# Expert dispatch buffer in DRAM: preparation of the per-expert token rows before the scatter, and the semaphore counts that go with it

A Trainium2 kernel in raw Bass, reviewed for correctness before it was run.

## The reference

~~~python
import math
import jax
import jax.numpy as jnp
from jax import lax
import numpy as np
D_MODEL = 1024
BATCH = 1
SEQ = 1024
DEPTH = 1
DEC_BATCH = 8
DEC_SEQ = 4
PAST_LEN = 8192
PAGE_SIZE = 128
DN_HEADS = 8
DN_HEAD_DIM = 64
DN_WIDTH = DN_HEADS * DN_HEAD_DIM
QKV_DIM = 3 * DN_WIDTH
CONV_W = 4
DN_CHUNK = 64
S5_GROUP_CH = 16
S5_WIDTH = D_MODEL // 2
S5_GROUPS = S5_WIDTH // S5_GROUP_CH
S5_STATE = 64
IN_COLS = QKV_DIM + DN_WIDTH + 2 * DN_HEADS + S5_WIDTH + 2 * D_MODEL
MOE_GROUPS = 4
EXPERTS_PER_GROUP = 8
N_EXPERTS = MOE_GROUPS * EXPERTS_PER_GROUP
TOP_K = 2
EXPERT_FF = 256
RMS_EPS = 1e-6
L2_EPS = 1e-6
kernel_name = 'hybrid_gdn_s5_hmoe_step'
def _rmsnorm(x, w):
    xf = x.astype(jnp.float32)
    y = xf * lax.rsqrt(jnp.mean(xf * xf, axis=-1, keepdims=True) + RMS_EPS)
    return (y * w.astype(jnp.float32)).astype(x.dtype)
def _l2norm(x):
    xf = x.astype(jnp.float32)
    return xf * lax.rsqrt(jnp.sum(xf * xf, axis=-1, keepdims=True) + L2_EPS)
def _causal_conv(x, buf, w):
    t = x.shape[1]
    xp = jnp.concatenate([buf.astype(x.dtype), x], axis=1)
    out = sum(xp[:, i:i + t] * w[i] for i in range(CONV_W))
    return jax.nn.silu(out), xp[:, t:]
def _gated_delta(q, k, v, g, beta, s0):
    bsz, t, nh, dk = q.shape
    dv = v.shape[-1]
    c = min(DN_CHUNK, t)
    pad = (-t) % c
    if pad:
        pw = ((0, 0), (0, pad), (0, 0))
        q = jnp.pad(q, pw + ((0, 0),))
        k = jnp.pad(k, pw + ((0, 0),))
        v = jnp.pad(v, pw + ((0, 0),))
        g = jnp.pad(g, pw)
        beta = jnp.pad(beta, pw)
    n = (t + pad) // c
    def chunks(a):
        a = a.reshape((bsz, n, c, nh) + a.shape[3:])
        return jnp.moveaxis(a, 3, 1)
    q, k, v, g, beta = map(chunks, (q, k, v, g, beta))
    q = q * (dk ** -0.5)
    gc = jnp.cumsum(g, axis=-1)
    causal = jnp.tril(jnp.ones((c, c), dtype=bool))
    strict = jnp.tril(jnp.ones((c, c), dtype=bool), k=-1)
    diff = gc[..., :, None] - gc[..., None, :]
    decay = jnp.where(causal, jnp.exp(jnp.where(causal, diff, 0.0)), 0.0)
    kb = k * beta[..., None]
    a_mat = jnp.where(strict, jnp.einsum('bhncd,bhnsd->bhncs', kb, k) * decay, 0.0)
    eye = jnp.eye(c, dtype=jnp.float32)
    rhs = jnp.concatenate([v * beta[..., None], kb * jnp.exp(gc)[..., None]], axis=-1)
    sol = lax.linalg.triangular_solve(a_mat + eye, rhs, left_side=True, lower=True, unit_diagonal=True)
    u_val, w_k = sol[..., :dv], sol[..., dv:]
    qk = jnp.einsum('bhncd,bhnsd->bhncs', q, k) * decay
    q_dec = q * jnp.exp(gc)[..., None]
    k_dec = k * jnp.exp(gc[..., -1:] - gc)[..., None]
    d_last = jnp.exp(gc[..., -1])
    def step(s, inp):
        u_c, w_c, qk_c, qd_c, kd_c, dl_c = inp
        v_new = u_c - jnp.einsum('bhcd,bhde->bhce', w_c, s)
        o_c = jnp.einsum('bhcd,bhde->bhce', qd_c, s) + jnp.einsum('bhcs,bhse->bhce', qk_c, v_new)
        s = s * dl_c[..., None, None] + jnp.einsum('bhcd,bhce->bhde', kd_c, v_new)
        return s, o_c
    xs = tuple(jnp.moveaxis(a, 2, 0) for a in (u_val, w_k, qk, q_dec, k_dec, d_last))
    s_fin, o = lax.scan(step, s0, xs)
    o = jnp.transpose(o, (1, 0, 3, 2, 4)).reshape(bsz, n * c, nh, dv)[:, :t]
    return o, s_fin
def _s5(u, h0_re, h0_im, lam_re, lam_im, log_step, b_re, b_im, c_re, c_im, s5_d):
    bsz, t, _ = u.shape
    uf = u.astype(jnp.float32)
    ug = uf.reshape(bsz, t, S5_GROUPS, S5_GROUP_CH)
    lr, li = lam_re.astype(jnp.float32), lam_im.astype(jnp.float32)
    dt = jnp.exp(log_step.astype(jnp.float32))[:, None]
    mag = jnp.exp(lr * dt)
    ab_re, ab_im = mag * jnp.cos(li * dt), mag * jnp.sin(li * dt)
    den = lr * lr + li * li
    nr, ni = ab_re - 1.0, ab_im
    f_re = (nr * lr + ni * li) / den
    f_im = (ni * lr - nr * li) / den
    bu_re = jnp.einsum('btgc,gpc->btgp', ug, b_re.astype(jnp.float32))
    bu_im = jnp.einsum('btgc,gpc->btgp', ug, b_im.astype(jnp.float32))
    x_re = f_re * bu_re - f_im * bu_im
    x_im = f_re * bu_im + f_im * bu_re
    hr0, hi0 = h0_re.astype(jnp.float32), h0_im.astype(jnp.float32)
    x_re = x_re.at[:, 0].add(ab_re * hr0 - ab_im * hi0)
    x_im = x_im.at[:, 0].add(ab_re * hi0 + ab_im * hr0)
    a_re = jnp.broadcast_to(ab_re, x_re.shape)
    a_im = jnp.broadcast_to(ab_im, x_im.shape)
    def combine(e1, e2):
        a1r, a1i, b1r, b1i = e1
        a2r, a2i, b2r, b2i = e2
        return (a2r * a1r - a2i * a1i, a2r * a1i + a2i * a1r,
                a2r * b1r - a2i * b1i + b2r, a2r * b1i + a2i * b1r + b2i)
    _, _, h_re, h_im = lax.associative_scan(combine, (a_re, a_im, x_re, x_im), axis=1)
    y = (jnp.einsum('btgp,gcp->btgc', h_re, c_re.astype(jnp.float32))
         - jnp.einsum('btgp,gcp->btgc', h_im, c_im.astype(jnp.float32)))
    y = y.reshape(bsz, t, S5_WIDTH) + s5_d.astype(jnp.float32) * uf
    return y, h_re[:, -1], h_im[:, -1]
def _hier_moe(h, w_rc, w_rf, w_eu, w_ed):
    bsz, t, d = h.shape
    tok = h.reshape(bsz * t, d)
    pc = jax.nn.softmax((tok @ w_rc).astype(jnp.float32), axis=-1)
    g_sel = jnp.argmax(pc, axis=-1)
    p_sel = jnp.max(pc, axis=-1)
    fine = (tok @ w_rf).astype(jnp.float32).reshape(-1, MOE_GROUPS, EXPERTS_PER_GROUP)
    fine_sel = jnp.sum(fine * jax.nn.one_hot(g_sel, MOE_GROUPS, dtype=jnp.float32)[:, :, None], axis=1)
    pf = jax.nn.softmax(fine_sel, axis=-1)
    top_w, top_i = lax.top_k(pf, TOP_K)
    top_w = top_w / jnp.sum(top_w, axis=-1, keepdims=True) * p_sel[:, None]
    expert_idx = g_sel[:, None] * EXPERTS_PER_GROUP + top_i
    combine_w = jnp.sum(jax.nn.one_hot(expert_idx, N_EXPERTS, dtype=jnp.float32) * top_w[..., None], axis=1)
    combine_w = combine_w.astype(h.dtype)
    out = jnp.zeros_like(tok)
    for gi in range(MOE_GROUPS):
        sl = slice(gi * EXPERTS_PER_GROUP, (gi + 1) * EXPERTS_PER_GROUP)
        hu = jnp.einsum('nd,edf->nef', tok, w_eu[sl])
        gate, up = hu[..., :EXPERT_FF], hu[..., EXPERT_FF:]
        act = jax.nn.silu(gate) * up * combine_w[:, sl, None]
        out = out + jnp.einsum('nef,efd->nd', act, w_ed[sl])
    return out.reshape(bsz, t, d)
def _block(x, state, p):
    (norm_mix_w, w_in, conv_w, a_log, dt_bias, head_norm_w, w_a_up,
     lam_re, lam_im, log_step, b_re, b_im, c_re, c_im, s5_d, w_glu, w_b_up, w_o,
     norm_ffn_w, w_rc, w_rf, w_eu, w_ed) = p
    conv_buf, s_delta, h_re, h_im = state
    bsz, t, _ = x.shape
    h = _rmsnorm(x, norm_mix_w)
    proj = h @ w_in
    cuts = [int(i) for i in np.cumsum([QKV_DIM, DN_WIDTH, DN_HEADS, DN_HEADS, S5_WIDTH, D_MODEL])]
    qkv, z, a, b, u, gate_a, gate_b = jnp.split(proj, cuts, axis=-1)
    qkv, conv_new = _causal_conv(qkv, conv_buf, conv_w)
    q, k, v = jnp.split(qkv, 3, axis=-1)
    shp = (bsz, t, DN_HEADS, DN_HEAD_DIM)
    q = _l2norm(q.reshape(shp))
    k = _l2norm(k.reshape(shp))
    v = v.reshape(shp).astype(jnp.float32)
    g = -jnp.exp(a_log.astype(jnp.float32)) * jax.nn.softplus(a.astype(jnp.float32) + dt_bias.astype(jnp.float32))
    beta = jax.nn.sigmoid(b.astype(jnp.float32))
    o, s_new = _gated_delta(q, k, v, g, beta, s_delta.astype(jnp.float32))
    o = _rmsnorm(o, head_norm_w) * jax.nn.silu(z.reshape(shp).astype(jnp.float32))
    y_a = o.reshape(bsz, t, DN_WIDTH).astype(x.dtype) @ w_a_up
    ys, hr_new, hi_new = _s5(u, h_re, h_im, lam_re, lam_im, log_step, b_re, b_im, c_re, c_im, s5_d)
    ys = jax.nn.gelu(ys).astype(x.dtype)
    ys = ys * jax.nn.sigmoid(ys @ w_glu)
    y_b = ys @ w_b_up
    mixed = (jax.nn.sigmoid(gate_a) * y_a + jax.nn.sigmoid(gate_b) * y_b) @ w_o
    x = x + mixed
    x = x + _hier_moe(_rmsnorm(x, norm_ffn_w), w_rc, w_rf, w_eu, w_ed)
    return x, (conv_new, s_new, hr_new, hi_new)
def setup_inputs(seed: int = 0) -> dict:
    key = jax.random.key(seed)
    ks = jax.random.split(key, 48)
    cnt = [0]
    f32 = jnp.float32
    def nk():
        cnt[0] += 1
        return ks[cnt[0] - 1]
    def nrm(shape, scale):
        return jax.random.normal(nk(), shape, f32) * scale
    def unif(shape, lo, hi):
        return jax.random.uniform(nk(), shape, f32, lo, hi)
    L = DEPTH
    x_prompt = nrm((BATCH, SEQ, D_MODEL), 1.0)
    x_sample = nrm((DEC_BATCH, DEC_SEQ, D_MODEL), 1.0)
    state_conv = nrm((L, DEC_BATCH, CONV_W - 1, QKV_DIM), 1.0)
    state_delta = nrm((L, DEC_BATCH, DN_HEADS, DN_HEAD_DIM, DN_HEAD_DIM), 0.1)
    state_ssm_re = nrm((L, DEC_BATCH, S5_GROUPS, S5_STATE), 0.1)
    state_ssm_im = nrm((L, DEC_BATCH, S5_GROUPS, S5_STATE), 0.1)
    norm_mix_w = 1.0 + nrm((L, D_MODEL), 0.02)
    w_in = nrm((L, D_MODEL, IN_COLS), D_MODEL ** -0.5)
    conv_w = nrm((L, CONV_W, QKV_DIM), CONV_W ** -0.5)
    a_log = jnp.log(unif((L, DN_HEADS), 1.0, 16.0))
    dt0 = jnp.exp(unif((L, DN_HEADS), math.log(1e-3), math.log(1e-1)))
    dt_bias = dt0 + jnp.log(-jnp.expm1(-dt0))
    head_norm_w = 1.0 + nrm((L, DN_HEAD_DIM), 0.02)
    w_a_up = nrm((L, DN_WIDTH, D_MODEL), DN_WIDTH ** -0.5)
    s5_lambda_re = -0.5 + nrm((L, S5_GROUPS, S5_STATE), 0.01)
    s5_lambda_im = jnp.pi * jnp.arange(S5_STATE, dtype=f32) + nrm((L, S5_GROUPS, S5_STATE), 0.01)
    s5_log_step = unif((L, S5_GROUPS), math.log(1e-3), math.log(1e-1))
    s5_b_re = nrm((L, S5_GROUPS, S5_STATE, S5_GROUP_CH), (2 * S5_GROUP_CH) ** -0.5)
    s5_b_im = nrm((L, S5_GROUPS, S5_STATE, S5_GROUP_CH), (2 * S5_GROUP_CH) ** -0.5)
    s5_c_re = nrm((L, S5_GROUPS, S5_GROUP_CH, S5_STATE), S5_STATE ** -0.5)
    s5_c_im = nrm((L, S5_GROUPS, S5_GROUP_CH, S5_STATE), S5_STATE ** -0.5)
    s5_d = nrm((L, S5_WIDTH), 1.0)
    w_glu = nrm((L, S5_WIDTH, S5_WIDTH), S5_WIDTH ** -0.5)
    w_b_up = nrm((L, S5_WIDTH, D_MODEL), S5_WIDTH ** -0.5)
    w_o = nrm((L, D_MODEL, D_MODEL), D_MODEL ** -0.5)
    norm_ffn_w = 1.0 + nrm((L, D_MODEL), 0.02)
    w_router_coarse = nrm((L, D_MODEL, MOE_GROUPS), D_MODEL ** -0.5)
    w_router_fine = nrm((L, D_MODEL, MOE_GROUPS * EXPERTS_PER_GROUP), D_MODEL ** -0.5)
    w_expert_up = nrm((L, N_EXPERTS, D_MODEL, 2 * EXPERT_FF), D_MODEL ** -0.5)
    w_expert_down = nrm((L, N_EXPERTS, EXPERT_FF, D_MODEL), EXPERT_FF ** -0.5)
    norm_final_w = 1.0 + nrm((D_MODEL,), 0.02)
    return {'x_prompt': x_prompt, 'x_sample': x_sample, 'state_conv': state_conv,
            'state_delta': state_delta, 'state_ssm_re': state_ssm_re, 'state_ssm_im': state_ssm_im,
            'norm_mix_w': norm_mix_w, 'w_in': w_in, 'conv_w': conv_w, 'a_log': a_log,
            'dt_bias': dt_bias, 'head_norm_w': head_norm_w, 'w_a_up': w_a_up,
            's5_lambda_re': s5_lambda_re, 's5_lambda_im': s5_lambda_im, 's5_log_step': s5_log_step,
            's5_b_re': s5_b_re, 's5_b_im': s5_b_im, 's5_c_re': s5_c_re, 's5_c_im': s5_c_im,
            's5_d': s5_d, 'w_glu': w_glu, 'w_b_up': w_b_up, 'w_o': w_o, 'norm_ffn_w': norm_ffn_w,
            'w_router_coarse': w_router_coarse, 'w_router_fine': w_router_fine,
            'w_expert_up': w_expert_up, 'w_expert_down': w_expert_down, 'norm_final_w': norm_final_w}
def reference(x_prompt, x_sample, state_conv, state_delta, state_ssm_re, state_ssm_im,
              norm_mix_w, w_in, conv_w, a_log, dt_bias, head_norm_w, w_a_up,
              s5_lambda_re, s5_lambda_im, s5_log_step, s5_b_re, s5_b_im, s5_c_re, s5_c_im,
              s5_d, w_glu, w_b_up, w_o, norm_ffn_w, w_router_coarse, w_router_fine,
              w_expert_up, w_expert_down, norm_final_w):
    bp = x_prompt.shape[0]
    xp, xs = x_prompt, x_sample
    conv_p, delta_p, ssr_p, ssi_p = [], [], [], []
    conv_s, delta_s, ssr_s, ssi_s = [], [], [], []
    for l in range(DEPTH):
        params = (norm_mix_w[l], w_in[l], conv_w[l], a_log[l], dt_bias[l], head_norm_w[l], w_a_up[l],
                  s5_lambda_re[l], s5_lambda_im[l], s5_log_step[l], s5_b_re[l], s5_b_im[l],
                  s5_c_re[l], s5_c_im[l], s5_d[l], w_glu[l], w_b_up[l], w_o[l], norm_ffn_w[l],
                  w_router_coarse[l], w_router_fine[l], w_expert_up[l], w_expert_down[l])
        zero_state = (jnp.zeros((bp, CONV_W - 1, QKV_DIM), x_prompt.dtype),
                      jnp.zeros((bp, DN_HEADS, DN_HEAD_DIM, DN_HEAD_DIM), jnp.float32),
                      jnp.zeros((bp, S5_GROUPS, S5_STATE), jnp.float32),
                      jnp.zeros((bp, S5_GROUPS, S5_STATE), jnp.float32))
        xp, st_p = _block(xp, zero_state, params)
        xs, st_s = _block(xs, (state_conv[l], state_delta[l], state_ssm_re[l], state_ssm_im[l]), params)
        conv_p.append(st_p[0]); delta_p.append(st_p[1]); ssr_p.append(st_p[2]); ssi_p.append(st_p[3])
        conv_s.append(st_s[0]); delta_s.append(st_s[1]); ssr_s.append(st_s[2]); ssi_s.append(st_s[3])
    y_prompt = _rmsnorm(xp, norm_final_w)
    y_sample = _rmsnorm(xs, norm_final_w)
    return (y_prompt, y_sample,
            jnp.stack(conv_p), jnp.stack(delta_p), jnp.stack(ssr_p), jnp.stack(ssi_p),
            jnp.stack(conv_s), jnp.stack(delta_s), jnp.stack(ssr_s), jnp.stack(ssi_s))
_drawn_inputs = setup_inputs
def setup_inputs(seed=0):
    import zlib
    import numpy as np
    out = dict(_drawn_inputs(seed))
    spreads = {}
    factors = {}
    for name, (base, spread) in spreads.items():
        noise = np.random.default_rng([zlib.crc32(name.encode()), seed]).standard_normal(out[name].shape)
        drawn = base * np.exp(spread * noise) if base else spread * noise
        out[name] = jnp.asarray(drawn.astype(out[name].dtype))
    for name, factor in factors.items():
        out[name] = (out[name] * factor).astype(out[name].dtype)
    return out
~~~

## The kernel before

This version passed the check below.

Parts that the change does not touch are left out, as marked.

~~~python
from contextlib import ExitStack
import concourse.bass as bass
from concourse import mybir
F32 = mybir.dt.float32
I32 = mybir.dt.int32
ALU = mybir.AluOpType
ACT = mybir.ActivationFunctionType
AX = mybir.AxisListType.X
D = 1024
SEQ = 1024
NB, TS = 8, 4
NS = NB * TS
NT = SEQ + NS
KD = D // 128
TT_ = (NT + 127) // 128
H, DH = 8, 64
HP = H // 2
C = 64
NC_ = SEQ // C
HC = C // 2
DN = H * DH
QKV = 3 * DN
NF = QKV // 128
G, P5, GC = 32, 64, 16
GA = G // 2
SW = G * GC
L = 8
K5 = SEQ // L
KS = K5 + NB
NG, EG = 4, 8
E = NG * EG
FF = 256
EPS = 1e-6
NTILE = (2 * NT + E * 127) // 128
TGROUP = 4
CONV_ROWS = 4 * 12
NBK = 3
TBK = NT // NBK
KB0 = TBK // L
ARENA = 50020
NEG = -1e4
PI = 3.14159265358979
MAGIC = 12582912.0
# ... lines 44 to 50 left out
def hybrid_step(nc, x_p, x_s, st_conv, st_delta, st_re, st_im, norm_mix, w_in, conv_w, a_log, dt_bias, head_norm,
# ... lines 52 to 55 left out
    with ctx:
        def sb(name, shape, dt=F32):
            return ctx.enter_context(nc.sbuf_tensor(name, shape, dt))
        def dram(name, shape, dt=F32):
            return nc.dram_tensor(name, shape, dt, kind="Internal").ap()
        def sem(name):
            return ctx.enter_context(nc.semaphore(name))
# ... lines 63 to 74 left out
        h2_d = dram("h2_d", (NT, D))
        x_d = dram("x_d", (E * 128, D))
        idx_d = dram("idx_d", (NTILE * 128, 1))
        y_d = dram("y_d", (NTILE * 128, D))
        os_d = dram("os_d", (TS, NB, DN))
        shift_id = sb("shift_id", [128, 128 + (L - 1) * GC])
# ... lines 81 to 86 left out
        W_MIX, W_FFN, W_CONV, W_HN = 0, KD, 2 * KD, 2 * KD + CONV_ROWS
# ... lines 88 to 101 left out
        WR = KD * NT
        NWR = 3
        wring = [at(WR + i * KD * 128, KD, 128) for i in range(NWR)]
        STG = WR + NWR * KD * 128
        stage = [at(STG + i * L * KS, L * KS) for i in range(2)]
        R = STG + 2 * L * KS
# ... lines 108 to 110 left out
        U = at(R, G, KS)
# ... lines 112 to 117 left out
        CN = at(nat + 512, 2, 2, 128)
        P7 = at(nat + 1024, 7, 128)
        LAM = at(nat + 1920, 3, 128)
        LS = at(nat + 2304, 2)
        SM = at(nat + 2306, 12, 128)
        DN_ = at(nat + 3842, GC)
        PARN = at(nat + 3858, 128)
        r += 12288
        XO = r
        X = [at(r, GA, KS), at(r + GA * KS, GA, KS)]
# ... lines 128 to 130 left out
        NHB = 1 + K5 + NB
        HB = [at(r, GA, NHB), at(r + GA * NHB, GA, NHB)]
        CSTN = at(r, 12, 128)
# ... lines 134 to 138 left out
        STN = [at(r + 4096, 128), at(r + 4096 + 128, 128)]
# ... lines 140 to 142 left out
        CT = [at(r + 512, GA, GC), at(r + 768, GA, GC)]
# ... lines 144 to 155 left out
        FINO = at(R + G * KS, 4, 128)
        r = R
        RAW = [at(r + i * 1088, 1088) for i in range(2)]
        ACC = [at(r + 2176 + i * NT, NT) for i in range(2)]
        KST = at(r + 4288, NT)
        RN = at(r + 5344, NT)
# ... lines 162 to 164 left out
        KB = [at(i * 512, HP, 128) for i in range(2)]
        KDr = [at(1024 + i * 512, HP, 128) for i in range(2)]
        VB = [at(2048 + i * 512, HP, 128) for i in range(2)]
# ... lines 168 to 171 left out
        KZ = at(r, NC_, 2, C)
        GB, DTt = at(r, NC_, C), at(r + SEQ, NC_, C)
        r += 2048
        QT = at(r, HP, NT)
        r += HP * NT
        KN, VN = at(r, HP, NC_, C), at(r + 4096, HP, NC_, C)
        r += 8192
        NA = at(r, C, C)
        PRo = r + 4096
        PR = at(PRo, 2048)
        gc_row = at(ARENA - 1124, SEQ)
        TP = at(r + 6144, C, C)
        S2 = [at(r + 6144 + i * 512, HP, 128) for i in range(2)]
        TB_ORDER = (3, 0, 1, 2)
        NAb = at(r, 2 * (HC * C + HC)).rearrange("p (s x) -> p s x", s=2)
        TPb = at(r + 6144, 2 * (HC * C + HC)).rearrange("p (s x) -> p s x", s=2)
        TB = [at(o, NC_, 128) for o in (r, r + 2048, r + 4096, R + 6400)]
# ... lines 189 to 192 left out
        KQ = at(r, HP, NC_, C)
# ... lines 194 to 196 left out
        W_O = at(0, KD, D)
        WAU = at(WR, 4, D)
        MIX = at(R, KD, NT)
        q = R + 8448 + HP * NT
        WBU = at(q, 4, D)
        x1 = at(q, TT_, D)
        GT = [[at(q + 9216 + (2 * i + j) * NT, NT) for j in range(2)] for i in range(2)]
        ZT = [at(q + 9216 + 4 * NT, NT), at(q + 9216 + 5 * NT, NT)]
        SQ2, RN2 = [at(R + i * NT, NT) for i in range(2)], [at(R + (2 + i) * NT, NT) for i in range(2)]
        OSN = at(ARENA - 1124, HP, 128)
        Y2 = at(q + 8192 + 10240, 4, NT)
        assert q + 18432 + 4 * NT <= ARENA
        NWE = 3
        WU = [at(i * 6144, KD, 2 * FF) for i in range(NWE)]
        WD = [at(i * 6144 + 4096, 2, D) for i in range(NWE)]
# ... lines 212 to 219 left out
        JF = at(2 * TT_ * D, D)
# ... lines 221 to 228 left out
        WF = at(q + 8480, D)
        q += 9504
        WB = at(q, D)
# ... lines 232 to 248 left out
        NOV = NTILE - E
        SKIP = 8192.0
# ... lines 251 to 256 left out
        PX = sb("PX", [128, 4, 2, C])
# ... lines 258 to 261 left out
        VS = sb("VS", [128, 3, TS, NB])
        CV = sb("CV", [128, 2, 3 + 3 * NB])
        st = sb("st", [128, 8])
        P = ctx.enter_context(nc.psum_tensor("P", [128, 8, 512], F32))
# ... lines 266 to 343 left out
        s_wau = sem("s_wau")
        s_wbu = sem("s_wbu")
        s_gt = [sem("s_gt0"), sem("s_gt1")]
        s_ya = sem("s_ya")
        s_yf = sem("s_yf")
        s_mix = sem("s_mix")
        s_wo = sem("s_wo")
        s_xr = [sem("s_xr0"), sem("s_xr1")]
        s_x = [sem(f"s_xt{i}") for i in range(3)] + s_z + s_gt + s_xr
        s_wb = sem("s_wb")
        s_wt = sem("s_wt")
        s_x1 = sem("s_x1")
        s_sq3 = sem("s_sq3")
        s_h2 = sem("s_h2")
        s_h2d = [sem("s_h2d0"), sem("s_h2d1")]
        s_h2s = [s_ygd, s_U]
        H2S = [16 * L * 4, 16 * L]
        s_io = sem("s_io")
        s_ex = sem("s_ex")
        s_exa = sem("s_exa")
        s_M = sem("s_M")
        s_pos = sem("s_pos")
        s_zid = sem("s_zid")
        s_sct = sem("s_sct")
        s_idn = sem("s_idn")
        s_idx = sem("s_idx")
        s_te = sem("s_te")
        s_yz = sem("s_yz")
        s_wd = [sem(f"s_wd{i}") for i in range(NWE)]
        s_xg = [sem("s_xg0"), sem("s_xg1")]
        s_up = sem("s_up")
        s_ga = sem("s_ga")
        s_ha = sem("s_ha")
        s_dn = sem("s_dn")
        s_yoa = sem("s_yoa")
        s_yov = sem("s_yov")
        s_yod = [sem("s_yod0"), sem("s_yod1")]
        s_yg = [sem(f"s_yg{i}") for i in range(3)]
        s_acc = sem("s_acc")
        s_sqf = sem("s_sqf")
        s_yout = sem("s_yout")
        s_yst = [sem("s_yst0"), sem("s_yst1")]
        s_wf = sem("s_wf")
        s_hat = sem("s_hat")
        s_xgT6 = sem("s_xgT6")
        s_xgT7 = sem("s_xgT7")
        s_qsd = [sem("s_qsd0"), sem("s_qsd1")]
        s_inv = sem("s_inv")
        s_na = sem("s_na")
        s_naz = [sem("s_naz0"), sem("s_naz1")]
        s_db = sem("s_db")
        s_dr = sem("s_dr")
        s_kzz = sem("s_kzz")
        s_vs = sem("s_vs")
        s_px = sem("s_px")
        s_cvo = [sem("s_cvo0"), sem("s_cvo1")]
        N7_X = 3 + 4 + L + 6
        N7_Y = GA // 2
        N_CONST = 16
        COL_Z, COL_AB = QKV, QKV + DN
        COL_U = COL_AB + 2 * H
        COL_G = COL_U + SW
        JOBS = [("u", j) for j in range(4)] + [("z", j) for j in range(4)] + [("g", j) for j in range(8)]
        N_JOBS_S5 = len(JOBS)
        J_W, J_Y = 5, 12
        AB = len(JOBS)
        JOBS += [("ab", 0)] + [(kind, hp) for hp in range(HP) for kind in "qkv"]
        N_JOBS_QKV = len(JOBS)
        JOBS += [("g", 8 + j) for j in range(8)]
        N_JOBS = len(JOBS)
        QSTEPS = range(AB, N_JOBS_QKV + 2)
        def job_col(kind, j):
            return {"u": COL_U, "z": COL_Z, "g": COL_G, "q": 0, "k": DN, "v": 2 * DN}[kind] + 128 * j
        def w_count(n):
            return 16 * (n // NWR + 1 + (n >= AB and n % NWR == AB % NWR))
        def up_count(i):
            return w_count(max(n for n in range(N_JOBS) if n % NWR == i % NWE)) + 16 * (i // NWE + 1)
        def post1(m):
            return JOBS[m] if AB < m < N_JOBS_QKV else None
        def f_tile(m):
            kind, hp = JOBS[m]
            return {"q": 0, "k": HP, "v": 2 * HP}[kind] + hp
        def rows(i):
            return min(128, NT - 128 * i)
        w_view = w_in[0].rearrange("(k p) n -> p k n", p=128)
        def QK_COUNT(m):
            return 2 * ((m - AB - 1) // 3) + min(2, (m - AB - 1) % 3 + 1)
        def KZ_COUNT(m):
            return 2 * ((m - AB - 1) // 3) + (m - AB - 1) % 3
        n7_scan = N7_X + N7_Y + 1 + 12 + sum({"q": 1 + 1, "k": 1 + 2 + 2 + 1, "v": 1 + 2 + 1}[k] for k, _ in
                                       JOBS[AB + 1:N_JOBS_QKV]) + 2 * HP
        def N7_R(i):
            return n7_scan + NC_ + i + 1
        def expert_tiles(eng, run):
            run(0, E)
            eng.wait_ge(s_te, 1)
            count = eng.value_load(te_i[0:1, NTILE:NTILE + 1], min_val=0, max_val=NTILE)
            for lo in range(E, NTILE, TGROUP):
                with eng.If(count > lo):
                    run(lo, lo + TGROUP)
        Z_PARTS = 8
        EARLY = NWE
        sent = {}
        block = ctx.enter_context(nc.Block())
        @block.gpsimd
        def _(pool):
            link = Count(pool, s_const)
            link(pool.memset(shift_id[:], 0.0))
            link(pool.affine_select(out=shift_id[:], in_=shift_id[:], compare_op=ALU.not_equal, fill=1.0, base=0,
                                    pattern=[[-1, 128 + (L - 1) * GC]], channel_multiplier=1))
            link(pool.memset(cst[:, 0:1], EPS))
            link(pool.memset(cst[:, 1:2], PI / 2))
            link(pool.memset(cst[:, 2:3], 1.0))
            link(pool.memset(head_ones[:], 0.0))
            link(pool.memset(head_ones[0:64, 0:64], 1.0))
            link(pool.memset(head_ones[64:128, 64:128], 1.0))
            link(pool.memset(head_sel[:], 0.0))
            link(pool.affine_select(out=head_sel[:], in_=head_sel[:], compare_op=ALU.not_equal, fill=1.0, base=0,
                                    pattern=[[-2, HP], [-1, 2], [0, 64]], channel_multiplier=1))
            link(pool.memset(later[:], 1.0))
            link(pool.affine_select(out=later[:], in_=later[:], compare_op=ALU.is_ge, fill=0.0, base=-1,
                                    pattern=[[1, 128]], channel_multiplier=-1))
            link(pool.memset(ones[:], 1.0))
            link(pool.memset(zero[:], 0.0))
            pool.sem_inc(s_yz, 1)
            for b in range(2):
                link(pool.memset(stage[b].rearrange("p (s k) -> p s k", s=L)[:, 0:L - TS, K5:KS], 0.0))
            pl = Count(pool, s_pool)
            pool.wait_ge(s_HB, 1)
            for d in range(2):
                pl(pool.memset(Hz[d], 0.0))
            pool.sem_inc(s_HB, 1)
            pool.wait_ge(s_free, 2)
            pl(pool.memset(KZ[0:64, :, 1, :], 0.0))
            pl(pool.memset(KZ[64:128, :, 0, :], 0.0))
            pool.sem_inc(s_kzz, 1)
            pool.wait_ge(s_pairm, 1)
            pool.affine_select(out=NA, in_=NA, compare_op=ALU.is_ge, fill=NEG, base=-1, pattern=[[1, C], [-1, C]],
                               channel_multiplier=0).then_inc(s_pairm, 1)
            pool.wait_ge(s_yz, 1 + 16 * Z_PARTS)
            half = E * 128 // 2
            for b in range(2):
                pool.dma_start(x_d[half * b:half * b + half, :], y_d[128 * E:128 * E + half, :]).then_inc(s_sct, 16)
            for hp in range(HP):
                pool.wait_ge(s_sel, hp + 1)
                for b in range(2):
                    h = slice(64 * b, 64 * b + 64)
                    pool.affine_select(out=DTt[h], in_=DTt[h], compare_op=ALU.is_ge, fill=NEG, base=0,
                                       pattern=[[0, NC_], [1, C]], channel_multiplier=-1).then_inc(s_selm, 1)
                pool.wait_ge(s_sele, hp + 1)
                pl(pool.tensor_tensor(KQ[:, hp], KQ[:, hp], DTt, ALU.mult))
                qv = QT[:, hp, 0:SEQ].rearrange("p (c i) -> p c i", i=C)
                pool.tensor_tensor(qv, qv, GB, ALU.mult).then_inc(s_selo, 1)
                pool.wait_ge(s_selo, hp + 1)
            for hp in TB_ORDER:
                if hp == TB_ORDER[1]:
                    pool.wait_ge(s_inv, 1)
                    pool.wait_ge(s_na, 17)
                pl(pool.memset(TB[hp][0:64, :, 64:128], 0.0))
                pl(pool.memset(TB[hp][64:128, :, 0:64], 0.0))
                pool.sem_inc(s_tbz, 1)
            pool.wait_ge(s_td, 16)
            for b in range(2):
                pl(pool.memset(NAz[b], 0.0))
            pool.sem_inc(s_tbz, 1)
            pool.wait_ge(s_jev, N_JOBS)
            for ring in (KB, KDr, VB):
                for b in range(2):
                    pl(pool.memset(ring[b], 0.0))
            pool.sem_inc(s_rings, 1)
            for c in range(NC_):
                for ring, src, q, used in ((KB, KN, 1, s_wT), (VB, VN, 0, s_vu), (KDr, KN, 2, s_ou)):
                    if c >= 2:
                        pool.wait_ge(used, c - 1)
                    for b in range(2):
                        h = slice(64 * b, 64 * b + 64)
                        ins = pool.tensor_tensor(ring[c % 2][h, :, h], src[h, :, c, :],
                                                 N1[h, q, :, c].unsqueeze(2).broadcast_to([64, HP, 64]), ALU.mult)
                        if b == 0:
                            pl(ins)
                    ins.then_inc(s_kb, 1)
                    pool.wait_ge(s_kb, 3 * c + 1 + (KB, VB, KDr).index(ring))
            pool.wait_ge(s_mix, 1)
            pl(pool.iota(tok_i[:], pattern=[[128, TT_]], base=0, channel_multiplier=1))
            pl(pool.iota(des_i[:], pattern=[[1, NTILE]], base=0, channel_multiplier=0))
            pl(pool.memset(idx_n[:], 0.0))
            pool.sem_inc(s_io, 1)
            pool.wait_ge(s_sct, 32)
            for i in range(TT_):
                n = rows(i)
                pool.wait_ge(s_h2, i + 1)
                pool.wait_ge(s_pos, i + 1)
                for j in range(2):
                    pool.indirect_dma_start(x_d, bass.IndirectOffsetOnAxis(pos_i[0:n, j, i:i + 1], 0), h2[i % 2][0:n, :],
                                            None, bounds_check=E * 128 - 1, oob_is_err=False).then_inc(s_h2d[i % 2], 16)
            for b in range(2):
                pool.wait_ge(s_h2d[b], 32 * ((TT_ + 1 - b) // 2))
            def further_rows():
                pool.wait_ge(s_zid, 16)
                for b in range(2):
                    pool.wait_ge(s_h2s[b], H2S[b] + 16 * ((TT_ + 1 - b) // 2))
                for i in range(TT_):
                    n = rows(i)
                    for j in range(2):
                        pool.indirect_dma_start(idx_d, bass.IndirectOffsetOnAxis(ypos_i[0:n, j, i:i + 1], 0),
                                                tokf[0:n, i:i + 1], None).then_inc(s_sct, 16)
                pool.wait_ge(s_idx, 1)
            def run(lo, hi):
                if lo == E:
                    further_rows()
                for i in range(lo, hi):
                    if i >= 2:
                        pool.wait_ge(s_xgT7, i - 1)
                        pool.wait_ge(s_xgT6, i - 1)
                    if i < E:
                        pool.dma_start(xg[i % 2], x_d[128 * i:128 * i + 128, :]).then_inc(s_xg[i % 2], 16)
                    else:
                        pool.indirect_dma_start(xg[i % 2], None, h2_d, bass.IndirectOffsetOnAxis(idx_i[:, i:i + 1], 0)
                                                ).then_inc(s_xg[i % 2], 16)
                for b in range(2):
                    pool.wait_ge(s_yod[b], 16 * hi // 2)
            expert_tiles(pool, run)
            for i in range(TT_):
                n = rows(i)
                if i >= 3:
                    pool.wait_ge(s_acc, i - 2)
                for j in range(2):
                    pool.indirect_dma_start(yg[2 * i + j][0:n], None, y_d,
                                            bass.IndirectOffsetOnAxis(ypos_i[0:n, j, i:i + 1], 0)
                                            ).then_inc(s_yg[i % 3], 16)
        @block.tensor
        def _(pe):
            n6, n7 = [0], [0]
            def bank6():
                if n6[0]:
                    pe.wait_ge(s_6f, n6[0])
                n6[0] += 1
                return P[:, 6, :]
            def bank7():
                if n7[0]:
                    pe.wait_ge(s_7f, n7[0])
                n7[0] += 1
                return P[:, 7, :]
            def job(n, between=None):
                pe.wait_ge(s_w[n % NWR], w_count(n))
                if n >= 2:
                    pe.wait_ge(s_jev, n - 1)
                if post1(n - 2) and JOBS[n - 2][0] != "v":
                    pe.wait_ge(s_ssr, QK_COUNT(n - 2))
                b = NBK * (n % 2)
                w = wring[n % NWR]
                p = 64 if JOBS[n][0] == "ab" else 128
                for k in range(KD):
                    f, l = k == 0, k == KD - 1
                    for j in range(NBK):
                        m = pe.matmul(P[0:p, b + j, 0:TBK], w[:, k, 0:p], hT[:, k, TBK * j:TBK * j + TBK], start=f, stop=l)
                    if l:
                        m.then_inc(s_job, 1)
                    if between:
                        between(k)
            pe.wait_ge(s_const, 2)
            pe.wait_ge(s_par, 16 * 5)
            pe.transpose(bank6()[:, 0:65], PARN[0:65, :], ident[0:65, 0:65]).then_inc(s_6, 1)
            def first_job(j, k0):
                if (j, k0) == (0, 0):
                    pe.wait_ge(s_w[0], w_count(0))
                for k in range(k0, k0 + 4):
                    m = pe.matmul(P[:, j, 0:TBK], wring[0][:, k, :], hT[:, k, TBK * j:TBK * j + TBK], start=k == 0,
                                  stop=k == KD - 1)
                if (j, k0) == (NBK - 1, 4):
                    m.then_inc(s_job, 1)
            for i in range(TT_):
                n = rows(i)
                b = 6 - 2 * (i % 2)
                pe.wait_ge(s_xs, i + 1)
                pe.wait_ge(s_6f, max(i, 1))
                for k in range(KD):
                    m = pe.matmul(P[:, b + k // 4, 128 * (k % 4):128 * (k % 4) + n], xt[i][0:n, 128 * k:128 * k + 128],
                                  scale_of[i % 2][0:n, 0:n], start=True, stop=True)
                m.then_inc(s_6, 1)
                if i in (4, 5):
                    first_job(0, 4 * (i - 4))
                if i in (7, 8):
                    first_job(1, 4 * (i - 7))
            n6[0] = 1 + TT_
            pe.wait_ge(s_6f, 1 + TT_)
            first_job(2, 0)
            first_job(2, 4)
            pe.wait_ge(s_const, N_CONST)
            def discretized():
                pe.wait_ge(s_P7, 1)
                bank = bank6()
                for q in range(7):
                    pe.transpose(bank[:, GA * q:GA * q + GA], P7[0:GA, q, :], ident[0:GA, 0:GA])
                m = pe.transpose(bank[:, 128:128 + G], Dn2[0:G].rearrange("p a b -> p (a b)"), ident[0:G, 0:G])
                m.then_inc(s_6, 1)
            def parameters(k):
                if k == 3:
                    discretized()
                if k == 4:
                    pe.wait_ge(s_par2, 16 * (11 + 2 * GA))
                    bank = bank7()
                    for f in range(12):
                        m = pe.transpose(bank[:, 24 * f:24 * f + 24], CSTN[0:24, f, :], ident[0:24, 0:24])
                    m.then_inc(s_7, 1)
                if k == 6:
                    bank = bank7()
                    for d in range(2):
                        m = pe.transpose(bank[:, 128 * d:128 * d + 128], STN[d], ident)
                    m.then_inc(s_7, 1)
            def output_rows(k):
                if k == 1:
                    bank = bank7()
                    for q in range(4):
                        m = pe.transpose(bank[:, 128 * q:128 * q + 128], CN[:, q // 2, q % 2, :], ident)
                    m.then_inc(s_7, 1)
            job(1, parameters)
            job(2, output_rows)
            for n in range(3, J_W):
                job(n)
            def w_transposed(k):
                if k == 0:
                    pe.wait_ge(s_Wp, 1)
                d, q = k // 4, k % 4
                src = tmp[d].rearrange("p (a b) -> p a b", a=GA)
                bank, s_b = (bank6(), s_6) if q % 2 == 0 else (bank7(), s_7)
                for i in range(4):
                    m = pe.transpose(bank[:, 128 * i:128 * i + 128], src[:, 4 * q + i, :], ident)
# ... lines 672 to 849 left out
            for c in range(NC_):
                pe.wait_ge(s_wT, c + 1)
                pe.wait_ge(s_S, c + 1)
                S = S2[c % 2]
# ... lines 854 to 998 left out
        def _(dve):
# ... lines 1000 to 1133 left out
            Z = [HB[d][:, :, 1:K5 + 1] for d in range(2)]
# ... lines 1135 to 1571 left out
        def _(act):
# ... lines 1573 to 1912 left out
            def down(i):
# ... lines 1914 to 1918 left out
                act.wait_ge(s_yov, i + 1)
                act.dma_start(y_d[128 * i:128 * i + 128, :], yo[i % 2]).then_inc(s_yod[i % 2], 16)
            def run(lo, hi):
                gathered(lo)
# ... lines 1923 to 1945 left out
        def _(sp):
# ... lines 1947 to 1991 left out
                    sp.dma_start(yg_d[g].rearrange("g c s k -> s c g k")[s],
                                 Y5[s * GC:(s + 1) * GC, g]).then_inc(s_ygd, 16)
                sp.wait_ge(s_ygd, 16 * L * (j + 1))
                sp.dma_start(ygT[:, j], yg_d[g].rearrange("g c s k -> (g c) s k")).then_inc(s_ygT, 16)
            for n in range(J_Y + 3, N_JOBS_S5):
                weights(n)
            sp.wait_ge(s_fin, 4)
            for d, (os_, op) in enumerate(((re_s, re_p), (im_s, im_p))):
                sp.dma_start(os_[0].rearrange("n (a b) p -> (n a) (b p)", b=2), FINO[:, d, :]).then_inc(s_out, 16)
                sp.dma_start(op[0, 0].rearrange("(a b) p -> a (b p)", b=2), FINO[0:GA, 2 + d, :]).then_inc(s_out, 16)
            for n in range(N_JOBS_S5, N_JOBS_QKV):
                weights(n)
                if n == AB:
                    sp.dma_start(abp[:, 0:1], a_log.rearrange("a h -> h a")).then_inc(s_abp, 16)
                    sp.dma_start(abp[:, 1:2], dt_bias.rearrange("a h -> h a")).then_inc(s_abp, 16)
                if AB < n <= AB + Z_PARTS:
                    part = (NTILE - E) * 128 // Z_PARTS
                    first = 128 * E + part * (n - AB - 1)
                    sp.wait_ge(s_yz, 1)
                    sp.dma_start(y_d[first:first + part].rearrange("(p t) d -> p (t d)", p=128).rearrange("p (a b) -> p a b", b=128),
                                 zero[:].unsqueeze(1).broadcast_to([128, part * D // 128 // 128, 128])).then_inc(s_yz, 16)
                if n == AB + 3:
                    sp.wait_ge(s_ab, 4)
                    sp.dma_start(gc_d, gc_row[0:H, :]).then_inc(s_gcd, 16)
                    sp.dma_start(beta_d, G0[32:32 + H, 0:SEQ]).then_inc(s_gcd, 16)
                    for q, rows_ in enumerate((G1[0:H], G0[32:32 + H])):
                        for t in range(TS):
                            sp.dma_start(gs_d[q, t].rearrange("n h -> h n"), rows_[:, SEQ + t:NT:TS],
                                         allow_slow_non_contiguous=True).then_inc(s_gcd, 16)
                    sp.wait_ge(s_gcd, 16 * (2 + 2 * TS))
                    sp.dma_start(gcP[:, 0, :], gc_d.rearrange("h (c i) -> (h c) i", i=C)).then_inc(s_gcd, 16)
                    sp.dma_start(gcP[:, 1, :], beta_d.rearrange("h (c i) -> (h c) i", i=C)).then_inc(s_gcd, 16)
            for n in range(N_JOBS_QKV, N_JOBS_QKV + 3):
                weights(n)
            for sm in s_kk:
                sp.wait_ge(sm, sent[sm])
            sp.dma_start(TP.rearrange("p i j -> p (i j)"), kk_d.rearrange("a b c i j -> (a b c) (i j)")).then_inc(s_tp, 16)
            for sm in s_qsd:
                sp.wait_ge(sm, sent[sm])
            for v in range(2):
                p = slice(64 * v, 64 * v + 64)
                for o, src in ((qS, qs_d[0]), (kS, qs_d[1])):
                    sp.dma_start(o[p], src.rearrange("t n (h d) -> (n h) t d", h=H)).then_inc(s_ssl, 16)
                sp.dma_start(vS[p], qs_d[2].rearrange("t n (h d) -> (n h) t d", h=H)[:, :, 32 * v:32 * v + 32]).then_inc(s_ssl, 16)
                sp.dma_start(gS[p], gs_d[0].rearrange("t n h -> (n h) t"), allow_slow_non_contiguous=True).then_inc(s_ssl, 16)
                sp.dma_start(bS[p], gs_d[1].rearrange("t n h -> (n h) t"), allow_slow_non_contiguous=True).then_inc(s_ssl, 16)
                sp.dma_start(Ss[p], st_delta[0].rearrange("n h k v -> (n h) k v")[:, :, 32 * v:32 * v + 32]).then_inc(s_ssl, 16)
            for n in range(N_JOBS_QKV + 3, N_JOBS):
                weights(n)
            sp.wait_ge(s_na, 1)
            sp.dma_start(na_d.rearrange("a b c i j -> (a b c) i j"), NA[:, HC:C, 0:HC]).then_inc(s_na, 16)
            sp.wait_ge(s_inv, 1)
            sp.dma_start(t_d.rearrange("a b c i j -> (a b c) (i j)"), TP.rearrange("p i j -> p (i j)")).then_inc(s_td, 16)
            sp.wait_ge(s_td, 16)
            for j, hp in enumerate(TB_ORDER):
                sp.wait_ge(s_tbz, j + 1)
                for b in range(2):
                    sp.dma_start(TB[hp][64 * b:64 * b + 64, :, 64 * b:64 * b + 64],
                                 t_d[hp, b].rearrange("c j i -> j c i")).then_inc(s_tb[hp], 16)
            def lower(q):
                hp, c0 = q // 2, 8 * (q % 2)
                for b in range(2):
                    sp.dma_start(NAz[q % 2][64 * b + HC:64 * b + C, :, 64 * b:64 * b + HC],
                                 na_d[hp, b, c0:c0 + 8].rearrange("c i j -> i c j")).then_inc(s_naz[q % 2], 16)
            sp.wait_ge(s_tbz, HP + 1)
            sp.wait_ge(s_na, 17)
            lower(0)
            lower(1)
            for q in range(2, 2 * HP):
                sp.wait_ge(s_db, q)
                lower(q)
            sp.wait_ge(s_jev, N_JOBS)
            for sm in s_stg:
                sp.wait_ge(sm, sent[sm])
            sp.dma_start(WAU, w_a_up[0].rearrange("(k p) n -> p k n", p=128)).then_inc(s_wau, 16)
            sp.wait_ge(s_so, 1)
            for v in range(2):
                p = slice(64 * v, 64 * v + 64)
                sp.dma_start(os_d.rearrange("t n (h d) -> (n h) t d", h=H)[:, :, 32 * v:32 * v + 32], oS[p]).then_inc(s_so, 16)
                sp.dma_start(delta_s[0].rearrange("n h k v -> (n h) k v")[:, :, 32 * v:32 * v + 32], Ss[p]).then_inc(s_so, 16)
            sp.wait_ge(s_vn, 1)
            sp.wait_ge(s_so, 1 + 64)
            sp.dma_start(OSN[0:NS], os_d.rearrange("t n (a f) -> (t n) a f", a=HP)).then_inc(s_osl, 16)
            sp.wait_ge(s_S, NC_ + 1)
            for b in range(2):
                sp.dma_start(delta_p[0, 0].rearrange("(a b) k v -> b k a v", b=2)[b],
                             S2[NC_ % 2][64 * b:64 * b + 64, :, 64 * b:64 * b + 64]).then_inc(s_out, 16)
            sp.wait_ge(s_out, 96)
            sp.wait_ge(s_ou, NC_)
            for hp in range(2):
                sp.dma_start(ZT[hp], z_d[hp]).then_inc(s_z[hp], 16)
            sp.dma_start(WBU, w_b_up[0].rearrange("(k p) n -> p k n", p=128)).then_inc(s_wbu, 16)
            sp.wait_ge(s_os, 1)
            for k in range(4):
                sp.dma_start(Y2[:, k, :], y2_d[k]).then_inc(s_wbu, 16)
            def gates(m):
                if m >= 2:
                    sp.wait_ge(s_yf, NBK * (m - 1))
                for j in range(2):
                    sp.dma_start(GT[m % 2][j], gate_d[j, m]).then_inc(s_gt[m % 2], 16)
            gates(0)
            gates(1)
            for hp in range(2, HP):
                sp.wait_ge(s_o2, hp - 1)
                sp.dma_start(ZT[hp % 2], z_d[hp]).then_inc(s_z[hp % 2], 16)
            sp.dma_start(W_O, w_o[0].rearrange("(k p) n -> p k n", p=128)).then_inc(s_wo, 16)
            for m in range(2, KD):
                gates(m)
            sp.wait_ge(s_mix, 1)
            for i in range(TT_):
                if i >= 2:
                    sp.wait_ge(s_x1, i - 1)
                src = x_p[0, 128 * i:128 * i + 128, :] if i < 8 else x_s.rearrange("b t d -> (b t) d")
                sp.dma_start(xr[i % 2][0:rows(i), :], src).then_inc(s_xr[i % 2], 16)
                if i == 1:
                    sp.dma_start(WB, norm_ffn.broadcast_to([128, D])).then_inc(s_wb, 16)
                    sp.dma_start(WRr[:, :, 0:NG], w_rc[0].rearrange("(k p) n -> p k n", p=128)).then_inc(s_wb, 16)
                    sp.dma_start(WRr[:, :, NG:NG + E], w_rf[0].rearrange("(k p) n -> p k n", p=128)).then_inc(s_wb, 16)
                if i >= 1:
                    sp.wait_ge(s_h2, i)
                    sp.dma_start(h2_d[128 * i - 128:128 * i, :], h2[(i - 1) % 2]).then_inc(s_h2s[(i - 1) % 2], 16)
            sp.wait_ge(s_h2, TT_)
            sp.dma_start(h2_d[128 * (TT_ - 1):NT, :], h2[(TT_ - 1) % 2][0:rows(TT_ - 1), :]).then_inc(s_h2s[(TT_ - 1) % 2], 16)
            sp.dma_start(WF, norm_final.rearrange("(a d) -> a d", a=1).broadcast_to([128, D])).then_inc(s_wf, 16)
            sp.wait_ge(s_io, 1)
            sp.dma_start(idx_d.rearrange("(t p) a -> t (p a)", p=128), idx_n[:]).then_inc(s_zid, 16)
            def expert(i):
                b = i % NWE
                if i >= NWE:
                    sp.wait_ge(s_up, i - NWE + 1)
                e = i if i < E else sp.value_load(te_i[0:1, i:i + 1], min_val=0, max_val=E - 1)
                sp.dma_start(WU[b], w_eu[0, e].rearrange("(k p) f -> p k f", p=128)).then_inc(s_w[b], 16)
                if i >= NWE:
                    sp.wait_ge(s_dn, i - NWE + 1)
                sp.dma_start(WD[b], w_ed[0, e].rearrange("(k p) f -> p k f", p=128)).then_inc(s_wd[b], 16)
            sp.wait_ge(s_wt, TT_)
            for i in range(EARLY):
                expert(i)
            def run(lo, hi):
                if lo == E:
                    sp.wait_ge(s_sct, 32 + 16 * 2 * TT_)
                    sp.dma_start(idx_n[:], idx_d.rearrange("(t p) a -> t (p a)", p=128)).then_inc(s_idn, 16)
                for i in range(max(lo, EARLY), hi):
                    expert(i)
            expert_tiles(sp, run)
            for i in range(TT_):
                sp.wait_ge(s_yout, i + 1)
                dst = y_p[0, 128 * i:128 * i + 128, :] if i < 8 else y_s.rearrange("b t d -> (b t) d")
                sp.dma_start(dst, yout[i % 2][0:rows(i), :]).then_inc(s_yst[i % 2], 16)
            for b in range(2):
                sp.wait_ge(s_yst[b], 16 * ((TT_ + 1 - b) // 2))
            for sm in s_cvo:
                sp.wait_ge(sm, sent[sm])
_INS = ['x_prompt', 'x_sample', 'state_conv', 'state_delta', 'state_ssm_re', 'state_ssm_im', 'norm_mix_w', 'w_in',
        'conv_w', 'a_log', 'dt_bias', 'head_norm_w', 'w_a_up', 's5_lambda_re', 's5_lambda_im', 's5_log_step',
        's5_b_re', 's5_b_im', 's5_c_re', 's5_c_im', 's5_d', 'w_glu', 'w_b_up', 'w_o', 'norm_ffn_w',
        'w_router_coarse', 'w_router_fine', 'w_expert_up', 'w_expert_down', 'norm_final_w']
_OUTS = [(1, SEQ, D), (NB, TS, D), (1, 1, 3, QKV), (1, 1, H, DH, DH), (1, 1, G, P5), (1, 1, G, P5),
         (1, NB, 3, QKV), (1, NB, H, DH, DH), (1, NB, G, P5), (1, NB, G, P5)]
def kernel(**inputs):
    import numpy as _np
    import concourse.bacc as _bacc
    from concourse.bass_utils import run_bass_kernel_spmd as _run
    nc = _bacc.Bacc("TRN2", target_bir_lowering=False, num_devices=1)
    arrays, args = {}, []
    for name in _INS:
        a = _np.ascontiguousarray(inputs[name])
        arrays[f"in_{name}_dram"] = a
        args.append(nc.dram_tensor(f"in_{name}_dram", a.shape, mybir.dt.from_np(a.dtype), kind="ExternalInput").ap())
    for i, shape in enumerate(_OUTS):
        args.append(nc.dram_tensor(f"out_{i}_dram", shape, F32, kind="ExternalOutput").ap())
    hybrid_step(nc, *args)
    r = _run(nc, [arrays], core_ids=[0])
    return tuple(r.results[0][f"out_{i}_dram"] for i in range(len(_OUTS)))
~~~

## The change

The kernel scatters each token's normalised row into `x_d`, which holds 128 row slots per expert, and each expert tile then loads its 128 rows with one plain DMA. This version drops the two large copies that filled `x_d` with zeros from the zeroed tail of `y_d`, because only rows with an assigned token are gathered back at the end. That removes about 16.8 MB of DRAM writes and as much reading. The wait for the copies on GpSimd goes away, and the later wait on `s_sct` is lowered by their 32 increments.

~~~diff
--- before.py
+++ after.py
@@ -480,11 +480,8 @@
             pool.wait_ge(s_pairm, 1)
             pool.affine_select(out=NA, in_=NA, compare_op=ALU.is_ge, fill=NEG, base=-1, pattern=[[1, C], [-1, C]],
                                channel_multiplier=0).then_inc(s_pairm, 1)
             pool.wait_ge(s_yz, 1 + 16 * Z_PARTS)
-            half = E * 128 // 2
-            for b in range(2):
-                pool.dma_start(x_d[half * b:half * b + half, :], y_d[128 * E:128 * E + half, :]).then_inc(s_sct, 16)
             for hp in range(HP):
                 pool.wait_ge(s_sel, hp + 1)
                 for b in range(2):
                     h = slice(64 * b, 64 * b + 64)
@@ -527,9 +524,9 @@
             pl(pool.iota(tok_i[:], pattern=[[128, TT_]], base=0, channel_multiplier=1))
             pl(pool.iota(des_i[:], pattern=[[1, NTILE]], base=0, channel_multiplier=0))
             pl(pool.memset(idx_n[:], 0.0))
             pool.sem_inc(s_io, 1)
-            pool.wait_ge(s_sct, 32)
+            pass
             for i in range(TT_):
                 n = rows(i)
                 pool.wait_ge(s_h2, i + 1)
                 pool.wait_ge(s_pos, i + 1)
@@ -2128,9 +2125,9 @@
             for i in range(EARLY):
                 expert(i)
             def run(lo, hi):
                 if lo == E:
-                    sp.wait_ge(s_sct, 32 + 16 * 2 * TT_)
+                    sp.wait_ge(s_sct, 16 * 2 * TT_)
                     sp.dma_start(idx_n[:], idx_d.rearrange("(t p) a -> t (p a)", p=128)).then_inc(s_idn, 16)
                 for i in range(max(lo, EARLY), hi):
                     expert(i)
             expert_tiles(sp, run)
~~~

## The check

The check is the build for the chip, then a run in the instruction-level simulator with its race detector on. The run must end, and the outputs must be finite and agree with the reference within bounds. The ways it can end:

A. it passes
B. a data race: two accesses to the same memory (SBUF, PSUM or DRAM) that nothing orders, a PSUM bank conflict among them
C. a semaphore race: a wait that different increments can meet, or an increment or clear that is not ordered with a wait and can change what the wait sees
D. deadlock or hang: instructions wait on each other for ever, whether the build finds the cycle, the simulator stops, or the run times out
E. NaN or inf turns up in an output or on the way
F. wrong values: finite, but they differ from the reference by more than the check allows
G. a read of memory that was never written or still holds another tile's data, or an access out of bounds
H. the build refuses the kernel: no space, an operand or instruction that the hardware rules do not allow, or a check of the builder such as low-precision accumulation
I. the chip stops the program with an error

## The review, before the run

**Contents of `x_d` (highest risk).** `x_d` is an Internal DRAM tensor of `E * 128` = 4096 rows. Before the change, two copies of 2048 rows each gave every row a finite value. In the code shown, the only remaining writer is the scatter `pool.indirect_dma_start(x_d, bass.IndirectOffsetOnAxis(pos_i[0:n, j, i:i + 1], 0), ...)`.

That scatter writes one row per (token, choice). With `NT` = 1056 and top-2 routing it writes at most 2112 distinct rows, fewer when a position is out of bounds and skipped by `oob_is_err=False`. At least 1984 of the 4096 rows are therefore never written, whatever the routing.

The reader does not follow the routing. For every `i < E`, GpSimd runs `pool.dma_start(xg[i % 2], x_d[128 * i:128 * i + 128, :])`, a full 128-row load. An expert receives 66 rows on average, so a typical tile carries about 62 unwritten rows. The simulator holds NaN in such bytes, so `xg` gets NaN rows in nearly every tile.

**Can the NaN stay harmless?** The final gather uses `ypos_i` and reads only assigned rows of `y_d`. If every stage keeps token rows apart, the outputs could still be finite.

The weak step is the transpose of `xg` on TensorE (`s_xgT6`, `s_xgT7`). The Trainium skill's TensorE page gives the transpose as `in.T @ identity`, with tokens on the contraction axis. Evaluated as a product, one NaN row meets zeros of the identity, 0 * NaN is NaN, and all 128 tokens of the tile are lost.

If transpose mode only moves data, the NaN columns remain confined. They would still pass through the up matmul, the activation, the product and the down matmul, and be stored to `y_d`. NaN then appears in intermediate results even if no output gathers it. No line shown masks the unused rows.

**Counts on `s_sct`.** The two copies added 32. What remains is `2 * TT_` scatters into `idx_d`, each adding 16, which is 288 with `TT_` = 9. SP waits for `16 * 2 * TT_` = 288, an exact match. The GpSimd wait for 32 is replaced by `pass`, so nothing waits for the missing increments. A forgotten wait in an omitted part is possible but unlikely.

**Order on `x_d`.** Scatter before load is held by `pool.wait_ge(s_h2d[b], 32 * ((TT_ + 1 - b) // 2))`, which is 160 and 128 for five and four token tiles of two DMAs each. The removed copies were the only earlier writers, so no write-after-write hazard is left open.

**Order on the tail of `y_d`.** SP writes the zeros, and GpSimd still runs `pool.wait_ge(s_yz, 1 + 16 * Z_PARTS)` = 129. The later path to ScalarE's stores goes through GpSimd as before. Removing the copies also removes a reader of that tail, so it adds no race.

**Overflow tiles.** Tiles `i >= E` gather from `h2_d` through `idx_i`. `idx_n` is zeroed and stored to `idx_d` before the scatters (`s_zid`), so unused slots read row 0, which is finite. These tiles do not depend on the removed fill. The contrast shows that only the first 32 tiles lost their padding.

**Shapes, space and operands.** No tile, bank, access pattern or dtype changes, so the build sees nothing new. `xg` buffer reuse still waits for `s_xgT7` and `s_xgT6`.

**Numerics.** Assigned rows hold the same values as before. Finite but wrong results would need finite stale data, which never-written DRAM does not supply here.

**Least trust:** the 128-row load of `x_d` for `i < E`, now that only assigned rows have a writer. The main doubt is whether the simulator reports NaN in the data or refuses the unwritten read itself. A smaller doubt is a clean transpose that confines the NaN to rows nobody gathers.

Chances: A 14%, B 2%, C 1%, D 2%, E 63%, F 2%, G 14%, H 1%, I 1%.

Forecast: E.

## The result

The version produced NaN or inf.

~~~text
NonfiniteError: x_d has 58368 nan elements, 44.53125%
~~~

## Why

**The fault.** The change deletes the only printed lines that gave every row of `x_d` a value:

`pool.dma_start(x_d[half * b:half * b + half, :], y_d[128 * E:128 * E + half, :]).then_inc(s_sct, 16)`

With `half` = 2048 and two trips, these copies filled all 4096 rows with the zeros that SP had stored in the tail of `y_d`. The remaining printed writer is the scatter, `pool.indirect_dma_start(x_d, bass.IndirectOffsetOnAxis(pos_i[0:n, j, i:i + 1], 0), ...)`. It can write at most 2 * 1056 = 2112 rows, so at least 1984 rows have no writer.

The reader kept its full extent. For each `i < E`, GpSimd runs `pool.dma_start(xg[i % 2], x_d[128 * i:128 * i + 128, :])`, which takes all 128 rows of a block whether or not tokens were assigned to them.

**From there to the message.** The tool reports "x_d has 58368 nan elements, 44.53125%".

- 58368 / 0.4453125 = 131072 = 128 * 1024, which is one 128-row block of `x_d` and not the whole tensor of 4194304 elements.
- 58368 / 1024 = 57, so the NaN elements amount to exactly 57 whole rows of `D` elements. The other 71 rows had been written.

The size matches the plain load of one expert block. GpSimd reaches that load only after `pool.wait_ge(s_h2d[b], 32 * ((TT_ + 1 - b) // 2))`, that is 160 and 128, so every scatter had landed. The 57 rows are not late writes; nothing was going to write them. The simulator fills unwritten memory with NaN, and the check names `x_d`, so it objected to the data being read before any result of TensorE was in question.

**Repair.** No later version is shown. The smallest repair that the evidence supports is to put the removed lines back, because the version before the change passed.

- The two copies remove the fault: all 128 rows of each block have a defined value when they are loaded.
- `pool.wait_ge(s_sct, 32)` must return in place of `pass`. It orders the zero fill before the scatter into the same rows. Issuing both from GpSimd would not do so, since the Trainium skill's page "DMA: Bandwidth & Descriptors" says that DMAs on one queue are not ordered in completion.
- `sp.wait_ge(s_sct, 32 + 16 * 2 * TT_)` must return because the copies add 32 to the semaphore that SP counts. The lowered count, 288, was right for the changed code and had no part in the failure.

The restored fill cures the unwritten read. Whether it also changes any output is another question.

**Not settled.** The message does not name the trip of the expert loop. The loads start at `i` = 0, and that trip would fail first unless the first block had all 128 rows assigned. The run stopped before showing whether NaN in unassigned rows would reach an output. The final gather reads `y_d` through `ypos_i`, but the transposes and matmuls between are not all printed.

## On a chip

The code shows that unassigned rows of `x_d` would hold whatever DRAM held before, and nothing shown says what that is. Finite leftovers would probably stay in rows that the final gather through `ypos_i` does not fetch. A NaN or infinity bit pattern could spoil the assigned tokens of its tile if the transpose behaves arithmetically like the `in.T @ identity` that the skill's TensorE page gives, and nothing shown settles that.

## The review in hindsight

The forecast was right, and the deciding step was the comparison of writer and reader: "it writes at most 2112 distinct rows" against "a full 128-row load" for every `i < E`. Its estimate of about 62 unwritten rows per tile is close to the 57 in the message.

The part on whether "the NaN stay harmless" turned out not to matter. The message names `x_d` and counts one block of it, so the check stopped at the loaded data, and neither the transpose nor the final gather had to be judged. The review calls the transpose "the weak step", which concerns the spread of the NaN, further down than the run got. Under "Least trust" it names the load itself, where the error appeared, and asks how the simulator would report the unwritten read.

The semaphore counts it worked out (288 on `s_sct`, 160 and 128 on `s_h2d`) agree with the code. The run reported no race or hang before this error, but it stopped before the scatters into `idx_d`, so it did not test the wait for 288.

## What to carry to other kernels

When a change removes a fill of a buffer, compare the rows that the remaining writers are sure to write with the rows that each reader loads. A scatter that covers only assigned rows does not serve a reader that takes whole blocks. That no final result uses the padding does not get it past a check that tests the data as it is read. Divide the counts in the tool's message by the row length: here they gave one block of 128 rows, with 57 whole rows unwritten.
